# A change to a kernel

A Trainium2 kernel in raw Bass. Each change is traced through the code before it is run; then its result is given, and at the end why.

## The inputs

From the reference program:

~~~python
D_MODEL = 2048
BATCH = 1
SEQ = 256
DEPTH = 1
MEM_LEN = 256
MIX_W = D_MODEL
LRU_W = MIX_W // 4
LRU_BLOCKS = 4
LRU_CONV = 4
LRU_C = 8.0
ML_W = 3 * MIX_W // 8
ML_HEADS = 4
ML_DH = ML_W // ML_HEADS
ML_QKV_BLOCK = 4
ML_CONV = 4
ML_CHUNK = 128
MO_W = MIX_W - LRU_W - ML_W
MO_HEADS = 6
MO_DH = MO_W // MO_HEADS
MOBA_BLOCK = 256
MOBA_TOPK = 3
MOBA_Q_CHUNK = 16
XA_HEADS = 4
XA_DH = 128
XA_W = XA_HEADS * XA_DH
RMS_EPS = 1e-6
LN_EPS = 1e-5
NEG_INF = -1e30
SPLIT_SIZES = (LRU_W, LRU_W, ML_W, ML_W, ML_W, ML_HEADS, ML_HEADS, MO_W, MO_W, MO_W, MO_W)
IN_COLS = sum(SPLIT_SIZES)
SPLIT_POINTS = tuple(int(v) for v in np.cumsum(SPLIT_SIZES)[:-1])
DEPTH_2 = 2
GRID_W = 64
CTX_LEN = 256
N_MIXERS = 2
N_POOL_LAYERS = (DEPTH_2 + N_MIXERS - 1) // N_MIXERS
N_MLA_LAYERS = DEPTH_2 // N_MIXERS
POOL_WIDTH = D_MODEL
POOL_GROUPS = 4
POOL_GROUP_DIM = POOL_WIDTH // POOL_GROUPS
POOL_WINDOWS = (2, 4, 8, 16)
MLA_HEADS = 16
Q_LORA_RANK = 512
KV_LORA_RANK = 512
Q_BLOCK = 128
def setup_inputs(seed=0):
    out = dict(first_inputs(seed))
    for name, value in second_inputs(seed + 1).items():
        if name != "x":
            out[name + "_2"] = value
    return out
def setup_inputs(seed=0):
    import zlib
    import numpy as np
    out = dict(_drawn_inputs(seed))
    spreads = {}
    factors = {'mix_norm_g': 2.87,
     'lru_ba': 8.0,
     'lru_bx': 8.0,
     'ml_conv_b': 5.031,
     'ml_bi': 64.0,
     'ml_norm_g': 7.864,
     'xa_norm_g': 8.0,
     'mem_norm_g': 8.0,
     'ada_b_2': 3.274,
     'pool_b_grp_2': 8.0,
     'mla_q_norm_2': 3.429}
    for name, (base, spread) in spreads.items():
        noise = np.random.default_rng([zlib.crc32(name.encode()), seed]).standard_normal(out[name].shape)
        drawn = base * np.exp(spread * noise) if base else spread * noise
        out[name] = jnp.asarray(drawn.astype(out[name].dtype))
    for name, factor in factors.items():
        out[name] = (out[name] * factor).astype(out[name].dtype)
    return out
~~~

## The kernel

This version passes the check below. Parts that the changes do not touch are left out, as marked.

~~~python
from contextlib import ExitStack
import numpy as np
import concourse.bass as bass
from concourse import mybir
F32 = mybir.dt.float32
F32R = mybir.dt.float32r
ACT = mybir.ActivationFunctionType
ALU = mybir.AluOpType
AX = mybir.AxisListType
P = 128
T = 256
D = 2048
KD = D // P
GW = 512
KC = 4
# ... lines 16 to 28 left out
        self.width = width or tiles * P
        self.pack = pack
        self.half = half
        self.src = src
        self.dest = dest
        self.col0 = col0
        self.korder = korder or list(range(chunks))
# ... lines 36 to 41 left out
def plan(steps):
# ... lines 43 to 45 left out
    last = {}
    for p in steps:
        p.chunk0, p.tile0 = chunk, tile
# ... lines 49 to 54 left out
        if p.banks != banks:
            turn, banks = 0, p.banks
        if p.first is not None:
            turn = p.first
        for i in range(p.groups):
            for n in range(p.tiles):
                if p.banks == 2:
                    bank = 2 * (i % 2) + n // 2
                    count[p.freed[n]] += 1
                    p.bank[i, n], p.bank_wait[i, n] = bank, None if n % 2 else last.get(bank)
# ... lines 65 to 70 left out
                p.bank[i, n], p.bank_wait[i, n] = bank, last.get(bank)
# ... lines 72 to 106 left out
XAK, XAV = 32, 36
CT0 = 16
YT0 = 32
KT, KTOK = 67, 73
MIXED = [16 + n for n in range(16)] + [67, 68, 69, 70, 48, 49, 50, 51]
# ... lines 112 to 114 left out
class Steps:
    def __init__(self, sem, order):
        self.sem, self.order, self.done = sem, {key: n + 1 for n, key in enumerate(order)}, 0
        self.chain = None
    def inc(self, ins, *key):
        self.done += 1
        assert self.order[key] == self.done, (key, self.order[key], self.done)
        ins.then_inc(self.sem, 1)
        if self.chain:
            self.chain.wait_ge(self.sem, self.done)
    def wait(self, eng, *key):
        eng.wait_ge(self.sem, self.order[key])
def build(nc, a, out):
# ... lines 128 to 131 left out
    kv = Product("kv", wkv, 4, 2, 4, 1, "root1", half=1, dest=XAK, banks=5, by_token=(1,))
    win_a = Product("win_a", w_in, 4, 6, 4, 1, "root1", dest=LX, by_token=(4,))
    win_b = Product("win_b", w_in, 4, 1, 3, 1, "root1", dest=LX + 24, col0=6 * GW)
    win_c = Product("win_c", w_in, 4, 6, 4, 1, "root1", dest=MIXED, col0=3336, banks=4, by_token=(3,))
# ... lines 136 to 138 left out
    xo = Product("xo", wo, 1, 4, 4, 1, "add1", src="ps", dest=0, banks=6, first=1)
# ... lines 140 to 144 left out
    kr = Product("kr", mw_in, 1, 1, 1, 2, "copy2", dest=("kr", 0), col0=2 * GW, width=64, pack="twice", banks=6)
# ... lines 146 to 157 left out
    products = [kv, win_a, win_b, win_c, mixa, mixo, xq, xo] + pool_chain + [cq, mg01, mg2, ckv, kr, mg3]
# ... lines 159 to 163 left out
    def chunk_of(p, i, j):
        return p.chunk0 + (MO_ORDER.index((i, j)) if p is mo else p.chunks * i + j)
    ada = {win_a: 1, po: 2}
# ... lines 167 to 173 stand in the diff
              xq: {(0, 1): 2, (0, 3): 2}, xo: {(0, 0): 4},
              pu[3]: {(0, 2): 1, (0, 3): 1}, pu[0]: {(0, 0): 1, (0, 1): 1, (0, 2): 2, (0, 3): 2}}
    STRIP0, STRIP1, FIRST_ROWS = 24, 76, 64
    SPARSE[po] = {(i, j): 2 if (i, j) < (3, 2) else 0 for i in range(4) for j in range(4)}
    UNITS, unit = {}, 0
    for p in products:
        for key in [(p.name, i, j) for i in range(p.groups) for j in range(p.chunks)]:
            n = SPARSE[p].get(key[1:], 0) if p in SPARSE else ada.get(p, 0)
            UNITS[key] = list(range(unit, unit + n))
# ... lines 183 to 187 left out
    with ctx:
        def sb(name, shape, dt=F32):
            return ctx.enter_context(nc.sbuf_tensor(name, shape, dt))
        def sem(name):
            return ctx.enter_context(nc.semaphore(name))
        all_steps = []
        def steps(name, order):
            st = Steps(sem(name), order)
            all_steps.append((name, st))
            return st
        BIG = sb("big", [P, NB, T])
        BIGR = nc.alloc_sbuf_tensor_at("big_rounded", [P, NB, T], F32R, offset=nc.sbuf_base - NB * T * 4)
        XS_AT = nc.sbuf_base
        XS = sb("operand", [P, KD, 2, 2 * T], F32R)
        PS_AT = nc.sbuf_base
        PS = sb("operand_small", [P, KC, 2, 2 * T], F32R)
        XSF = nc.alloc_sbuf_tensor_at("scratch", [P, KD, 2, 2 * T], F32, offset=XS_AT)
        PSF = nc.alloc_sbuf_tensor_at("scratch_small", [P, KC, 2, 2 * T], F32, offset=PS_AT)
        RAW = sb("raw", [P, 2, KC, GW])
# ... lines 207 to 212 left out
        PV = sb("vectors", [P, 3 * P])
# ... lines 214 to 217 left out
        ident = sb("ident", [P, P])
        ones = sb("ones", [P, P])
        RST = sb("rstd", [P, T])
        small = sb("small", [P, 64])
# ... lines 222 to 228 left out
        raw_ready = [[sem(f"raw_ready{n}{h}") for h in range(2)] for n in range(2)]
        hi_ready, lo_ready, chunk_done, tile_done = sem("hi_ready"), sem("lo_ready"), sem("chunk_done"), sem("tile_done")
        dve_freed, act_freed = sem("bank_freed_dve"), sem("bank_freed_act")
        gate_ready, resid = sem("gate_ready"), sem("residual_step")
        heads_high = sem("heads_high")
        ada_loaded = [sem("ada_loaded0"), sem("ada_loaded1")]
        late_loaded = [sem(f"late_loaded{n}") for n in range(2)]
        ada_summed, rows_moved, rows_turned = sem("ada_summed"), sem("ada_rows_moved"), sem("ada_rows_turned")
        gate_rows_in = sem("gate_rows_in")
        ada_link = sem("ada_link")
        strips_done, strip_columns = sem("ada_strips_done"), sem("strip_columns")
# ... lines 240 to 245 stand in the diff
        tile = lambda t: BIG[:, t, :]
        def spare(n):
            return XSF[:, n // 2, n % 2, T:2 * T]
        SMALL = PSF[:, :, :, :].rearrange("p k a t -> p (k a t)")
        blockmask, mlmask = spare(19)[:, 0:P], spare(19)[:, P:2 * P]
# ... lines 251 to 269 stand in the diff
            u -= max(0, min(u, STRIP1) - STRIP0)
            return 4 * u if u <= 160 - (STRIP1 - STRIP0) else 640 - 4 * (STRIP1 - STRIP0) + 2 * (u - 160 + STRIP1 - STRIP0)
# ... lines 272 to 301 left out
        def act_high(act, p, i, j):
            c = chunk_of(p, i, j)
            slot = c % 2
            for h in range(2):
                act.wait_ge(raw_ready[slot][h], 16 * (c // 2 + 1))
                if c >= 2:
                    act.wait_ge(chunk_done, 2 * (c - 2) + h + 1)
# ... lines 309 to 312 left out
        def dve_low(dve, p, i, j, parts=(0, 1)):
            c = chunk_of(p, i, j)
            slot = c % 2
            for h in parts:
# ... lines 317 to 321 left out
                ins.then_inc(lo_ready, 1)
        def wait_tile(eng, p, i, n):
            if i in p.by_token:
                n |= 1
            if n < p.tiles - 1:
                eng.wait_ge(tile_done, p.tile0 + n + 1 + (p.tiles - 1) * i)
            else:
                eng.wait_ge(chunk_done, 2 * (chunk_of(p, i, p.chunks - 1) + 1))
# ... lines 330 to 349 left out
        def act_evac(act, p, i, only=None):
            for n in range(p.tiles) if only is None else [only]:
# ... lines 352 to 354 left out
                elif p.kind == "copy2":
# ... lines 356 to 358 left out
                    if p.dest[0] == "pool_u":
                        if p.dest[1] < 3:
                            act.wait_ge(split_lo, splits[f"pp{p.dest[1] + 1}"] + n + 1)
# ... lines 362 to 397 left out
                elif p.kind == "gate2":
                    wait_tile(act, p, i, n)
                    if p is pgate[2]:
                        act.wait_ge(split_lo, splits["pp0"] + 4)
# ... lines 402 to 410 left out
        def dve_evac(dve, p, i, only=None):
            for n in range(p.tiles) if only is None else [only]:
# ... lines 413 to 442 left out
                elif p.kind == "root1":
                    wait_tile(dve, p, i, n)
                    nc.vector.tensor_tensor(d, PB[p.bank[i, n]][:, 0:T], RM if p is kv else RST[:, :], ALU.mult).then_inc(dve_freed, 1)
# ... lines 446 to 559 left out
        def pe_block(pe, p, i, j, n, k):
            slot = (p.chunk0 + p.chunks * i + j) % 2
            bank = PB[p.bank[i, n]]
            kk = p.korder[j] * KC + k
            hi, lo = HI[:, slot, k, n * P:(n + 1) * P], LO[:, slot, k, n * P:(n + 1) * P]
            first, last = j == 0 and k == 0, j == p.chunks - 1 and k == KC - 1
            if p.seqs == 1:
                x, out_ = (XS if p.src == "xs" else PS)[:, kk, :, p.half * T:(p.half + 1) * T], own_half(p, bank, n)
                first = first and not (p.banks == 2 and n % 2)
            elif p.src == "mixed":
                x, out_ = PS[:, kk - 12] if kk >= 12 else XS[:, kk], bank[:, :]
            else:
                x, out_ = (XS if p.src == "xs" else PS)[:, kk], bank[:, :]
            if p is cq:
                x, out_ = XS[:, kk, :, 0:T + 2], bank[:, 0:T + 2]
            if p.two_sums:
                pe.matmul(bank[:, :].rearrange("p (s t) -> p s t", s=2), hi, x, start=first, stop=False, skip_group_check=True)
            else:
                pe.matmul(out_, hi, x[:, 0, :], start=first, stop=False, skip_group_check=True)
                pe.matmul(out_, hi, x[:, 1, :], start=False, stop=False, skip_group_check=True)
            return pe.matmul(out_, lo, x[:, 0, :], start=False, stop=last, skip_group_check=True)
        def pe_bank(pe, p, i, n):
            if p.bank_wait[i, n]:
                pe.wait_ge(freed[p.bank_wait[i, n][0]], p.bank_wait[i, n][1])
# ... lines 584 to 599 left out
        def pe_chunk(pe, p, i, j, slab=None, between=None):
            c = p.chunk0 + p.chunks * i + j
            for h in range(2):
# ... lines 603 to 606 left out
                for n in range(p.tiles):
# ... lines 608 to 613 left out
                    elif h == 1 and j == p.chunks - 1:
                        ins.then_inc(tile_done, 1)
# ... lines 616 to 619 left out
        def pe_rope_keys(pe):
            slot, bank = kr.chunk0 % 2, PB[kr.bank[0, 0]][:, :]
            pe_bank(pe, kr, 0, 0)
            for h in range(2):
                pe.wait_ge(lo_ready, 2 * kr.chunk0 + h + 1)
# ... lines 625 to 629 left out
                ins.then_inc(chunk_done, 1)
        def pe_modulation(pe, u):
            if in_strips(u):
                pe_strips(pe, u)
            else:
                pe_ada(pe, u // 8)
        def pe_half(pe, p, j, seq, tiles, last):
            c = p.chunk0 + j
            for h in range(2):
                pe.wait_ge(lo_ready, 2 * c + h + 1)
                for n in tiles:
                    if seq and h == 0 and j == 0:
                        pe_bank(pe, p, 0, n)
                    for k in (2 * h, 2 * h + 1):
                        slot, kk = c % 2, p.korder[j] * KC + k
                        hi, lo = HI[:, slot, k, n * P:(n + 1) * P], LO[:, slot, k, n * P:(n + 1) * P]
                        x, out_ = XS[:, kk, :, seq * T:(seq + 1) * T], PB[p.bank[0, n]][:, seq * T:(seq + 1) * T]
# ... lines 647 to 649 left out
                if last and n == p.tiles - 1:
                    ins.then_inc(chunk_done, 1)
        def pe_tile(pe, p, n):
            if n == 0:
                pe.wait_ge(lo_ready, 2 * p.chunk0 + 1)
            pe_bank(pe, p, 0, n)
            for k in range(KC):
                if n == 0 and k == 2:
                    pe.wait_ge(lo_ready, 2 * p.chunk0 + 2)
                ins = pe_block(pe, p, 0, 0, n, k)
            if n == p.tiles - 1:
                ins.then_inc(chunk_done, 2)
            else:
                ins.then_inc(tile_done, 1)
        def pe_value_tile(pe, p, m):
            slot, n = p.chunk0 % 2, 2 * m + 1
            pe_bank(pe, p, 0, n)
            values = lambda buf, k: buf[:, slot, k, :].rearrange("p (n d) -> p n d", d=P)[:, 1:4:2, :]
            for t in range(2):
                tokens, out_ = slice(P * (2 * m + t), P * (2 * m + t + 1)), PB[p.bank[0, n]][:, T * t:T * t + T]
# ... lines 670 to 673 left out
            if m:
                ins.then_inc(chunk_done, 2)
            else:
                ins.then_inc(tile_done, 1)
# ... lines 678 to 743 left out
        def load_rows(eng, rows, src, h, loaded):
            eng.dma_start(rows[:, h], src[h * P:(h + 1) * P, :]).then_inc(loaded[h], 16)
        def row_squares(act, rows, h, sums, loaded):
            act.wait_ge(loaded[h], 16)
# ... lines 748 to 764 left out
        def dve_operand(dve, n, first, last):
            def low(k):
                dve.wait_ge(xh_ready, n["xh0"] + k + 1)
                hf, hi, lo = hf_tile(n, k), n["dst"](k, 0).bitcast(F32), n["dst"](k, 1)
                if n["shift"] is None:
                    nc.vector.tensor_sub(lo, hf, hi).then_inc(xs_ready, 1)
                else:
                    nc.vector.scalar_tensor_tensor(lo, hf, n["shift"](k), hi, ALU.add, ALU.subtract).then_inc(xs_ready, 1)
# ... lines 773 to 804 left out
        sc_act = sem("silu_c_sigmoid")
# ... lines 806 to 814 left out
        root_table = sem("root_table")
        front_act = steps("front_act_steps", [("h0", k) for k in range(4)] + [("hm", q) for q in range(1, 4)]
# ... lines 817 to 819 left out
        SQF = [BIG[:, 64:68, :], BIG[:, 68:72, :], BIG[:, 40:44, :], BIG[:, 44:48, :]]
        four_of = lambda t0, q: BIG[:, t0 + 4 * q:t0 + 4 * q + 4, :]
# ... lines 822 to 828 stand in the diff
                    if i == 0:
                        front_dve.wait(pe, "lm", j)
                    pe_chunk(pe, kv, i, j, slab_after(kv, i, j))
# ... lines 832 to 846 left out
                            ins = pe.matmul(PB[6][:, 0:T], ones[:, :], SQF[0][:, k, :], start=k == 0, stop=k == 3)
                        front_pe.inc(ins, "rx")
# ... lines 849 to 862 stand in the diff
                        front_act.inc(ins, "h0", k)
                if name != "h0":
                    front_act.inc(ins, name, q)
            def squares(t0, q, name):
                front_act.inc(s(SQF[q], four_of(t0, q), ACT.Square), name, q)
            memory_high = lambda q: channels_high(1, CT0, "mem_g", q, mem_in, "hm" if q else "h0")
# ... lines 869 to 874 stand in the diff
            memory_high(3)
            squares(CT0, 0, "sm")
            act_high(act, kv, 0, 2)
# ... lines 878 to 883 stand in the diff
            front_pe.wait(act, "rm")
            front_act.inc(s(RM, PB[5][:, 0:T], ACT.Sqrt, bias=EPS, scale=1.0 / D), "rm")
            for j in range(4):
                act_high(act, kv, 1, j)
# ... lines 888 to 915 left out
        def dve_front(dve):
            v, st = nc.vector, front_dve
            dve_setup(dve)
            dve.wait_ge(vec_in, 16)
            def channels_low(half, t0, gain, q, high, name):
                if high != "h0":
                    front_act.wait(dve, high, q)
                for k in range(4):
                    if high == "h0":
                        front_act.wait(dve, "h0", k)
# ... lines 926 to 934 left out
            memory_low = lambda q: channels_low(1, CT0, "mem_g", q, "hm" if q else "h0", "lm")
            x_low = lambda q: channels_low(0, 0, "mix_g", q, "hx", "lx")
            memory_low(0)
            dve_low(dve, kv, 0, 0)
            memory_low(1)
            dve_low(dve, kv, 0, 1)
            memory_low(2)
            memory_low(3)
            dve_low(dve, kv, 0, 2)
# ... lines 944 to 949 stand in the diff
            assert place["c"] == CCOL and place["c_ctx"] == CCOL + 16
            setup.wait(dve, "silu")
# ... lines 952 to 954 left out
            for j in range(4):
                dve_low(dve, kv, 1, j)
                if j == 0:
                    dve_evac(dve, kv, 0)
                x_low(j)
                if j == 2:
                    dve.wait_ge(ident_in, 16)
# ... lines 962 to 987 left out
            dve_low(dve, win_c, 0, 0)
            dve_evac(dve, win_b, 0)
            dve_strip_columns(dve)
# ... lines 991 to 1003 stand in the diff
                sp_chunk(sp, kv, 1, q)
            sp_product(sp, win_a)
            sp_product(sp, win_b)
        ends = {"pe": sem("stage_end_pe"), "act": sem("stage_end_act"), "dve": sem("stage_end_dve")}
# ... lines 1008 to 1012 left out
                if other != me:
                    eng.wait_ge(ends[other], stages[me])
# ... lines 1015 to 1020 stand in the diff
            st.inc(v.reciprocal(t, t), "rec")
            st.wait(dve, "rec")
            st.inc(v.tensor_tensor(z, y, t, ALU.mult), "z")
            st.wait(dve, "z")
# ... lines 1025 to 1036 stand in the diff
        MW = spare(18)[:, 0:72].rearrange("p (n t o) -> p n t o", n=3, t=6)
        mw_in = sem("ml_w_in")
        gb = small[:, 56:58]
        CCOL = 32
        sp4, spt, spz, spz2 = small[:, 0:4], small[:, 4:8], small[:, 8:12], small[:, 12:16]
        xc, ra, ix, lq = (lambda b, n=n: spare(n + b) for n in (0, 4, 8, 12))
        gb_in = sem("gate_bias_in")
# ... lines 1044 to 1072 left out
            lru_dve.inc(v.scalar_tensor_tensor(sp4, spz, 2.0, spt, ALU.mult, ALU.add), "sp")
# ... lines 1074 to 1120 left out
        split_hi, split_lo = sem("split_high"), sem("split_low")
        splits = {}
# ... lines 1123 to 1129 left out
        def dve_split(dve, name, k, src, dst, hi):
            dve.wait_ge(split_hi, splits[name] + k + 1)
            nc.vector.tensor_sub(dst, src, hi.bitcast(F32)).then_inc(split_lo, 1)
        def rows(n):
            return spare(n)[0:4, :]
        rF, rY, rT, rZ, rZ2, rB, rE, rM = (rows(n) for n in (26, 27, 22, 23, 24, 28, 29, 30))
# ... lines 1136 to 1143 left out
        fg_in, sel_in, lw_in = sem("forget_rows_in"), sem("sel_in"), sem("lru_w_in")
        mg_dve = steps("mg_dve", [("f",), ("i",)] + [(n,) for n in l1p_names()] + [("fm",), ("lf",), ("b0",), ("b1",),
# ... lines 1146 to 1149 left out
        def act_rates(act):
            s = nc.scalar.activation
            mg_dve.wait(act, "bm")
# ... lines 1153 to 1156 left out
        def act_weights(act, h):
            mg_dve.wait(act, "t", h)
# ... lines 1159 to 1189 left out
        def dve_weights(dve):
            v, st = nc.vector, mg_dve
            mg_pe.wait(dve, "cols")
# ... lines 1193 to 1200 left out
        def pe_mgates(pe):
            mg_act.wait(pe, "s1")
            mg_dve.wait(pe, "qe")
# ... lines 1204 to 1439 left out
        def act_beside(act, c):
# ... lines 1441 to 1470 left out
            elif c == 5:
                act_silu(act, 5)
                mg_dve.wait(act, "f")
# ... lines 1474 to 1511 left out
        def dve_beside(dve, c):
# ... lines 1513 to 1531 left out
            elif c == 5:
# ... lines 1533 to 1536 left out
                dve_low(dve, win_c, 1, 2)
                for n in range(3, 9):
                    dve_blocks(dve, n)
            elif c == 6:
                for n in range(9, 18):
# ... lines 1542 to 1549 stand in the diff
            elif c == 9:
                dve_maxima(dve)
            elif c == 10:
# ... lines 1553 to 1601 left out
        def pe_middle(pe):
# ... lines 1603 to 1606 left out
            pe.wait_ge(split_lo, splits["lru"] + 4)
# ... lines 1608 to 1653 left out
        dist_in = sem("distances_in")
        scale_o = float(P) ** -0.5
# ... lines 1656 to 1671 stand in the diff
        cr_out = lambda h: PB[5] if h % 2 == 0 else PB[xq.bank[0, 0]]
        cr_operand = lambda h, part: PS[:, h, part, 0:T]
        def pe_cross_scores(pe, h):
# ... lines 1675 to 1678 left out
            cr_pe.inc(ins, "s", h)
        def pe_cross(pe):
            def turn(h):
                cr_dve.wait(pe, "nr", h, 1)
                if h >= 2:
                    cr_act.wait(pe, "pt", h - 2)
                for kt in range(2):
                    for qt in range(2):
                        ins = pe.transpose(cr_turned(h)[:, kt * T + qt * P:kt * T + (qt + 1) * P],
                                           CL(h)[:, qt, kt * P:(kt + 1) * P], ident[:, :])
                cr_pe.inc(ins, "t", h)
            def output(h):
                cr_act.wait(pe, "pt", h)
                if h >= 2:
                    pe.wait_ge(split_lo, splits["xo"] + h - 1)
                for kt in range(2):
                    ins = pe.matmul(cr_out(h)[:, 0:T], cr_v(h)[:, kt * P:(kt + 1) * P], CP(h)[:, kt, :],
# ... lines 1696 to 1714 stand in the diff
            def turned(h):
                cr_pe.wait(act, "t", h)
                if h >= 2:
                    cr_pe.wait(act, "o", h - 2)
                cr_act.inc(s(CP(h).rearrange("p a t -> p (a t)"), cr_turned(h)[:, :], ACT.Copy), "pt", h)
            def high(h):
                cr_pe.wait(act, "o", h)
                act_split(act, "xo", h, cr_out(h)[:, 0:T], cr_operand(h, 0))
# ... lines 1723 to 1735 stand in the diff
        def dve_cross(dve):
            v, st = nc.vector, cr_dve
            def maxima(h):
                m = cr_stat(h)
                cr_pe.wait(dve, "s", h)
                st.inc(v.tensor_reduce(m[:, 0:2], cr_scores(h)[:, :].rearrange("p (q t) -> p q t", q=2), AX.X, ALU.max), "mx", h)
                st.inc(v.tensor_scalar(m[:, 0:2], m[:, 0:2], -scale_o, None, ALU.mult), "nm", h)
            def probs(h):
                m = cr_stat(h)
                cr_act.wait(dve, "e", h, 1)
                st.inc(v.reciprocal(m[:, 2:4], m[:, 2:4]), "rs", h)
                for qt in range(2):
                    st.inc(v.tensor_scalar(CL(h)[:, qt, :], CL(h)[:, qt, :], m[:, 2 + qt:3 + qt], None, ALU.mult), "nr", h, qt)
            def low(h):
                dve_split(dve, "xo", h, cr_out(h)[:, 0:T], cr_operand(h, 1), cr_operand(h, 0))
            dve_evac(dve, xq, 0, 0)
            dve_evac(dve, xq, 0, 1)
            maxima(0)
# ... lines 1754 to 1768 stand in the diff
        mb_zz = steps("moba_z_dve", [("z", h) for h in range(6)])
        mb_pe = steps("moba_pe", [("v",), ("s", 0), ("s", 1), ("t", 0), ("s", 2), ("t", 1), ("o", 0),
                                  ("s", 3), ("t", 2), ("o", 1), ("s", 4), ("t", 3), ("o", 2), ("s", 5), ("t", 4), ("o", 3),
                                  ("t", 5), ("o", 4), ("o", 5)])
        mb_act = steps("moba_act", [("v",), ("e", 0, 0), ("e", 0, 1), ("pt", 0)]
                       + [x for h in range(1, 6) for x in (("e", h, 0), ("e", h, 1), ("pt", h))])
        mb_dve = steps("moba_dve", [x for h in range(6) for x in
                                    [("l", h), ("mx", h), ("nm", h)] + ([("o", h - 2)] if h >= 2 else [])
# ... lines 1777 to 1781 left out
        def pe_moba(pe, c):
# ... lines 1783 to 1793 left out
            def turn_probs(h):
                mb_dve.wait(pe, "nr", h, 1)
                if h:
                    mb_act.wait(pe, "pt", h - 1)
# ... lines 1798 to 1802 left out
            def output(h):
                mb_act.wait(pe, "pt", h)
                if h:
                    mb_dve.wait(pe, "o", h - 1)
                else:
                    mb_act.wait(pe, "v")
                for kt in range(2):
                    ins = pe.matmul(PB[7][:, 0:T], tile(MV[h])[:, kt * P:(kt + 1) * P], MP(h)[:, kt, :],
                                    start=kt == 0, stop=kt == 1)
                mb_pe.inc(ins, "o", h)
            if c == 0:
                pe.wait_ge(dve_freed, win_c.free0 + 24)
# ... lines 1815 to 1829 left out
        def act_moba(act, c):
# ... lines 1831 to 1834 left out
            def exponentials(h):
                mb_dve.wait(act, "nm", h)
                if h >= 2:
                    mb_pe.wait(act, "t", h - 2)
                for qt in range(2):
                    mb_act.inc(s(ML(h)[:, qt, :], ML(h)[:, qt, :], ACT.Exp, bias=mb_stat(h)[:, qt:qt + 1], scale=scale_o,
                                 accum_out=mb_stat(h)[:, 2 + qt:3 + qt]), "e", h, qt)
            def probs(h):
                mb_pe.wait(act, "t", h)
                if h >= 2:
                    mb_pe.wait(act, "o", h - 2)
                mb_act.inc(s(MP(h).rearrange("p a t -> p (a t)"), PB[6][:, :], ACT.Copy), "pt", h)
            if c == 0:
                act.wait_ge(dve_freed, win_c.free0 + 24)
# ... lines 1849 to 1868 left out
        def dve_moba(dve, c):
            v, st, sl = nc.vector, mb_dve, slopes(6)
            def maxima(h):
                mb_pe.wait(dve, "s", h)
                if h >= 2:
                    mb_pe.wait(dve, "t", h - 2)
                st.inc(v.scalar_tensor_tensor(ML(h), DIST, sl[h] / scale_o, PB[5][:, :].rearrange("p (q t) -> p q t", q=2),
                                              ALU.mult, ALU.add), "l", h)
                st.inc(v.tensor_reduce(mb_stat(h)[:, 0:2], ML(h), AX.X, ALU.max), "mx", h)
                st.inc(v.tensor_scalar(mb_stat(h)[:, 0:2], mb_stat(h)[:, 0:2], -scale_o, None, ALU.mult), "nm", h)
            def probs(h):
                mb_act.wait(dve, "e", h, 1)
                st.inc(v.reciprocal(mb_stat(h)[:, 2:4], mb_stat(h)[:, 2:4]), "rs", h)
                for qt in range(2):
                    st.inc(v.tensor_scalar(ML(h)[:, qt, :], ML(h)[:, qt, :], mb_stat(h)[:, 2 + qt:3 + qt], None, ALU.mult),
                           "nr", h, qt)
            def output(h):
                mb_pe.wait(dve, "o", h)
                st.inc(v.tensor_tensor(tile(MZ[h]), PB[7][:, 0:T], tile(MZ[h]), ALU.mult), "o", h)
# ... lines 1888 to 1910 left out
        def dve_mods(dve, l, turn):
            v = nc.vector
            dve.wait_ge(rows_turned, turn + 1)
            four_cols = lambda ap: ap.rearrange("p (b n) -> p b n", n=4)
            for w in range(2):
                v.tensor_tensor(four_cols(MODS[:, 2 + w, :]), turned(turn)[:, w, 0:4, :], four_cols(V[f"ada_b{l}"][:, 0:16]), ALU.add).then_inc(md, 1)
                v.tensor_tensor(four_cols(MODS[:, w, :]), turned(turn)[:, w, 4:8, :], four_cols(V[f"ada_b{l}"][:, 16:32]), ALU.add).then_inc(md, 1)
# ... lines 1918 to 1928 left out
        def dve_gates(dve, l, turn):
            v = nc.vector
            dve.wait_ge(rows_turned, turn + 1)
            four_cols = lambda ap: ap.rearrange("p (b n) -> p b n", n=4)
            for w in range(2):
                v.tensor_tensor(four_cols(MODS[:, 4 + w, :]), turned(turn)[:, w, 8:12, :], four_cols(V[f"ada_b{l}"][:, 32:48]), ALU.add).then_inc(md, 1)
# ... lines 1935 to 1950 left out
        def pe_mixo(pe):
# ... lines 1952 to 1954 left out
            for c in range(8):
                i, j = divmod(c, 2)
                if c < 2:
                    pe.wait_ge(split_lo, splits["mo"] + (2, 6)[c])
# ... lines 1959 to 1974 left out
        def pe_query_end(pe):
            c = xq.chunk0 + 3
            pe.wait_ge(lo_ready, 2 * c + 1)
# ... lines 1978 to 1980 left out
            ins.then_inc(chunk_done, 1)
            pe_modulation(pe, UNITS["xq", 0, 3][0])
            pe.wait_ge(lo_ready, 2 * c + 2)
            for n in range(4):
                for k in (2, 3):
                    ins = pe_block(pe, xq, 0, 3, n, k)
                ins.then_inc(chunk_done if n == 3 else tile_done, 1)
# ... lines 1988 to 1991 left out
        def act_mixo(act):
# ... lines 1993 to 2001 left out
            for c in range(8):
# ... lines 2003 to 2005 left out
                if c == 1:
                    act.wait_ge(split_lo, splits["mo"] + 6)
                    for h in range(2):
                        load_rows(act, CTX_ROWS, a["ctx_2"][0], h, ctx_rows_in)
                    for q in range(4):
                        act.dma_start(four_of(CT0, q), a["ctx_t"][:, 4 * q:4 * q + 4, :]).then_inc(ctx_in[q], 16)
# ... lines 2012 to 2020 left out
            for j in range(4):
# ... lines 2022 to 2024 left out
                if j == 1:
                    act.wait_ge(chunk_done, 2 * (mixo.chunk0 + 8))
                if j in (1, 2):
                    act_norm_high(act, norms["pre0c"], 4 * j - 4, 4 * j)
                if j == 3:
# ... lines 2030 to 2033 left out
                    s(small[:, 63:64], EPS, ACT.Exp).then_inc(exp_table, 1)
        def dve_mixo(dve):
# ... lines 2036 to 2076 left out
            ctx_dve.wait(dve, "rx")
            dve_low(dve, xo, 0, 0, (0,))
# ... lines 2079 to 2103 stand in the diff
            pe_half(pe, pu[3], 0, 1, (0, 1), False)
            sums(3)
# ... lines 2106 to 2111 left out
            if slab_after(pu[3], 0, 1) is not None:
                pe_modulation(pe, slab_after(pu[3], 0, 1))
            pe_pools(pe)
        def act_xo(act):
            def squares(i):
                for n in range(4):
                    k = 4 * i + n
                    act.wait_ge(dve_freed, xo.free0 + k + 1)
# ... lines 2120 to 2122 left out
            nc.scalar.activation(small[:, 63:64], EPS, ACT.Sqrt).then_inc(root_table, 1)
# ... lines 2124 to 2167 left out
        PADW = T + 16
        UPAD = flat[:, 64 * T:64 * T + 4 * 2 * PADW].rearrange("p (n s t) -> p n s t", n=4, s=2)
# ... lines 2170 to 2173 left out
        edges_in = sem("edge_factors_in")
# ... lines 2175 to 2185 left out
        def dve_pool(dve, g, n):
# ... lines 2187 to 2192 left out
            src, width = UPAD[:, n], PADW
# ... lines 2194 to 2204 left out
            last = "el"
            if g:
# ... lines 2207 to 2209 left out
                last = "er"
            st.wait(dve, last, g, n)
# ... lines 2212 to 2215 left out
        def act_pooled(act, g, n):
            pool_dve.wait(act, "p", g, n)
            if g < 3:
                act.wait_ge(chunk_done, 2 * (pg[g + 1].chunk0 + 1))
# ... lines 2220 to 2226 left out
        def act_gated(act, q):
            last = pg[0] if q == 3 else pgate[0]
            act.wait_ge(chunk_done, 2 * (last.chunk0 + last.chunks))
# ... lines 2230 to 2235 left out
        def act_pools(act):
# ... lines 2237 to 2277 left out
            nc.scalar.activation(small[:, 63:64], EPS, ACT.Sqrt).then_inc(root_table, 1)
# ... lines 2279 to 2398 left out
        def pe_po_half(pe, j, h, seqs):
            c = po.chunk0 + 4 * 3 + j
            pe.wait_ge(lo_ready, 2 * c + h + 1)
            for n in range(4):
                for k in (2 * h, 2 * h + 1):
                    slot, kk = c % 2, po.korder[j] * KC + k
# ... lines 2405 to 2444 left out
        def act_shift_columns(act, k0, k1):
            out_, shift = shift_of(k0, k1, 0)
# ... lines 2447 to 2449 left out
        def dve_shift_columns(dve, k0, k1):
            out_, shift = shift_of(k0, k1, 1)
# ... lines 2452 to 2702 left out
            post_pe.inc(pe.matmul(PB[5][:, T:2 * T], ones[:, :], tile(68), start=True, stop=True, skip_group_check=True), "kv")
# ... lines 2704 to 2749 left out
        before = lambda j, u, n: divmod(4 * j + u - n, 4)
        out_bank = lambda u: PB[6] if u == 3 else PB[4]
        def pe_pairs(pe):
# ... lines 2753 to 2776 left out
            def probs(a, u):
                la_dve.wait(pe, "nr", a, u)
                if u:
                    la_act.wait(pe, "pt", a, u - 1)
                elif a:
                    la_act.wait(pe, "pt", a - 1, 3)
                for kt in range(4):
                    ins = pe.transpose(PB[7][:, kt * P:(kt + 1) * P], PP[u % 2][:, kt * P:(kt + 1) * P], ident[:, :])
                la_pe.inc(ins, "t", a, u)
            def output(a, u):
                la_act.wait(pe, "pt", a, u)
                pe.wait_ge(act_freed, ukv[a].free_act0 + 2)
                if u in (1, 2):
                    la_dve.wait(pe, "o", a, u - 1)
                elif u == 0 and a:
                    la_dve.wait(pe, "o", a - 1, 2)
                for kt in range(4):
                    ins = pe.matmul(out_bank(u)[:, 0:P], v_of(a, u // 2)[:, kt, :], PPT[u % 2][:, kt * P:(kt + 1) * P],
                                    start=kt == 0, stop=kt == 3)
                la_pe.inc(ins, "o", a, u)
# ... lines 2797 to 2849 left out
        def act_pairs(act):
            s = nc.scalar.activation
            def exponentials(a, u):
                m = AST[:, 2 * (u % 2):2 * (u % 2) + 2]
                la_dve.wait(act, "nm", a, u)
                b, w = before(a, u, 2)
                if b >= 0:
                    la_pe.wait(act, "t", b, w)
                la_act.inc(s(PP[u % 2], PB[5 + u % 2][:, :], ACT.Exp, bias=m[:, 0:1], scale=mla_scale, accum_out=m[:, 1:2]),
                           "e", a, u)
# ... lines 2860 to 2910 left out
        def dve_pairs(dve):
            v, st = nc.vector, la_dve
            def maxima(a, u):
                m = AST[:, 2 * (u % 2):2 * (u % 2) + 2]
                la_pe.wait(dve, "s", a, u)
                st.inc(v.tensor_reduce(m[:, 0:1], PB[5 + u % 2][:, :], AX.X, ALU.max), "mx", a, u)
                st.inc(v.tensor_scalar(m[:, 0:1], m[:, 0:1], -mla_scale, None, ALU.mult), "nm", a, u)
            def probs(a, u):
                m = AST[:, 2 * (u % 2):2 * (u % 2) + 2]
                la_act.wait(dve, "e", a, u)
                st.inc(v.reciprocal(m[:, 1:2], m[:, 1:2]), "rs", a, u)
                st.inc(v.tensor_scalar(PP[u % 2], PP[u % 2], m[:, 1:2], None, ALU.mult), "nr", a, u)
            def output(a, u):
                h, qt = u // 2, u % 2
                la_pe.wait(dve, "o", a, u)
                st.inc(v.tensor_tensor(OT[:, h, qt * P:(qt + 1) * P], out_bank(u)[:, 0:P],
                                       BIG[:, GATES[2 * a + h], qt * P:(qt + 1) * P], ALU.mult), "o", a, u)
# ... lines 2928 to 3033 left out
        SQS = small[:, 4:12].rearrange("p (i h) -> p h i", h=2)
# ... lines 3035 to 3040 left out
        def pe_token_part(pe, i, j, h, n):
            slot = chunk_of(mo, i, j) % 2
# ... lines 3043 to 3100 left out
        def act_mo(act):
# ... lines 3102 to 3112 left out
            for h in range(2):
                act_squares(act, 3, h)
                end_dve.wait(act, "b", h)
                last = SQS[:, h, 3:4]
                end_act.inc(s(last, last, ACT.Sqrt, bias=RT[:, h:h + 1], scale=1.0 / D), "r", h)
        def dve_by_gates(dve, i, h):
            end_act.wait(dve, "q", i, h)
            cols = slice(GW * i, GW * (i + 1))
            nc.vector.tensor_tensor(halves(YT[:, h, cols]), halves(PB[mo.bank[i, h]][:, :]), GATE[i], ALU.mult).then_inc(dve_freed, 1)
        def dve_mo(dve):
# ... lines 3123 to 3133 left out
            for h in range(2):
# ... lines 3135 to 3138 left out
                for i in range(4):
                    cols = slice(GW * i, GW * (i + 1))
# ... lines 3141 to 3152 left out
        def sp_out(sp):
            for n in range(8):
                h, cols = n // 4, slice(GW * (n % 4), GW * (n % 4 + 1))
# ... lines 3156 to 3251 left out
~~~

## The check

Each version is built for the chip and then run in the instruction-level simulator with its race detector on. The run must end, and the outputs must be finite and agree with the reference within bounds. A version can fail by a data race, a semaphore race, a deadlock, NaN or inf, wrong values, a read of memory that it has not written, or a refusal by the build. The simulator fills memory that was never written with NaN and refuses most reads of bytes that still belong to an earlier tile.

## Change 1, to the kernel above

~~~diff
--- before.py
+++ after.py
@@ -167,7 +167,7 @@
     ada.update({p: 1 for p in pu})
     ada.update({p: 2 for p in pg + pgate + uq[1:]})
     ada.update({p: 1 for p in ukv[0:7]})
-    SPARSE = {win_c: {divmod(c, 4): 2 for c in range(1, 24, 2)},
+    SPARSE = {win_c: {divmod(c, 4): 2 for c in (1, 3, 5, 7, 9, 10, 13, 15, 17, 19, 21, 23)},
               mixa: {key: 2 for key in ((0, 1), (1, 0), (1, 1), (2, 0), (2, 1), (3, 1))},
               mixo: {(i, 1): 2 for i in range(4)},
               mg2: {(0, 1): 1, (0, 2): 1}, ckv: {(0, j): 2 for j in range(4)}, kr: {(0, 0): 1},
@@ -240,6 +240,8 @@
         freed = {"dve": dve_freed, "act": act_freed}
         ident_in, blocks_in, mask_in, vec_in = [sem(n + "_in") for n in ("ident", "blockmask", "mlmask", "vectors")]
         mem_in, x_in, ctx_in = [[sem(f"{n}_in{q}") for q in range(4)] for n in ("mem", "x", "ctx")]
+        mem_begin = [sem(f"mem_begin{h}_in") for h in range(2)]
+        vec_rest_in = sem("vectors_rest_in")
         ctx_rows_in = [sem(f"ctx_rows_in{h}") for h in range(2)]
         hf_ready, xh_ready, xs_ready = sem("normed"), sem("operand_high"), sem("operand_ready")
         out_done, md = sem("out_done"), sem("modulation_step")
@@ -251,19 +253,21 @@
         block = ctx.enter_context(nc.Block())
         narrow = lambda buf: buf.rearrange("p k (a n) -> p (k a) n", n=P)
         def sp_chunk(sp, p, i, j):
+            for h in range(2):
+                sp_chunk_half(sp, p, i, j, h)
+        def sp_chunk_half(sp, p, i, j, h):
             c = chunk_of(p, i, j)
             slot = c % 2
             cols = slice(p.col0 + p.stride * i, p.col0 + p.stride * i + p.width)
-            for h in range(2):
-                if c >= 2:
-                    sp.wait_ge(lo_ready, 2 * (c - 2) + h + 1)
-                if p is kr:
-                    src = p.w[8 * h * P:8 * (h + 1) * P, cols].rearrange("(k p) n -> p k n", p=P)
-                    sp.dma_start(narrow(RAW[:, slot, 2 * h:2 * h + 2, :])[:, :, 0:64], src).then_inc(raw_ready[slot][h], 16)
-                    continue
-                row = (p.korder[j] * KC + 2 * h) * P
-                src = p.w[row:row + 2 * P, cols].rearrange("(k p) n -> p k n", p=P)
-                sp.dma_start(RAW[:, slot, 2 * h:2 * h + 2, 0:p.width], src).then_inc(raw_ready[slot][h], 16)
+            if c >= 2:
+                sp.wait_ge(lo_ready, 2 * (c - 2) + h + 1)
+            if p is kr:
+                src = p.w[8 * h * P:8 * (h + 1) * P, cols].rearrange("(k p) n -> p k n", p=P)
+                sp.dma_start(narrow(RAW[:, slot, 2 * h:2 * h + 2, :])[:, :, 0:64], src).then_inc(raw_ready[slot][h], 16)
+                return
+            row = (p.korder[j] * KC + 2 * h) * P
+            src = p.w[row:row + 2 * P, cols].rearrange("(k p) n -> p k n", p=P)
+            sp.dma_start(RAW[:, slot, 2 * h:2 * h + 2, 0:p.width], src).then_inc(raw_ready[slot][h], 16)
         def in_strips(u):
             return STRIP0 <= u < STRIP1
         def links(u):
@@ -822,7 +826,7 @@
         operand_of = lambda half, q, part: XS[:, 4 * q:4 * q + 4, part, half * T:(half + 1) * T]
         def pe_front(pe):
             setup.wait(pe, "ones")
-            for n in range(33):
+            for n in range(27):
                 pe.matmul(PB[7][:, 0:P], ones[:, :], ones[:, :], start=True, stop=True, skip_group_check=True)
             for i in range(2):
                 for j in range(4):
@@ -849,14 +853,16 @@
             pe_product(pe, win_b)
         def act_front(act):
             s = nc.scalar.activation
-            act.dma_start(PV[:, :], a["vectors"]).then_inc(vec_in, 16)
-            act.dma_start(ident[:, :], a["ident"]).then_inc(ident_in, 16)
+            act.dma_start(PV[:, 0:32], a["vectors"][:, 0:32]).then_inc(vec_in, 16)
             setup.wait(act, "eps")
             s(small[:, 63:64], EPS, ACT.Sigmoid).then_inc(sc_act, 1)
             act.wait_ge(vec_in, 16)
             def channels_high(half, t0, gain, q, loaded, name):
-                act.wait_ge(loaded[q], 16)
+                if name != "h0":
+                    act.wait_ge(loaded[q], 16)
                 for k in range(4):
+                    if name == "h0" and k % 2 == 0:
+                        act.wait_ge(mem_begin[k // 2], 16)
                     ins = s(operand_of(half, q, 0)[:, k, :], tile(t0 + 4 * q + k), ACT.Copy,
                             scale=V[gain][:, 4 * q + k:4 * q + k + 1])
                     if name == "h0":
@@ -869,6 +875,8 @@
             x_high = lambda q: channels_high(0, 0, "mix_g", q, x_in, "hx")
             memory_high(0)
             act_high(act, kv, 0, 0)
+            act.dma_start(PV[:, 32:3 * P], a["vectors"][:, 32:3 * P]).then_inc(vec_rest_in, 16)
+            act.dma_start(ident[:, :], a["ident"]).then_inc(ident_in, 16)
             memory_high(1)
             act_high(act, kv, 0, 1)
             memory_high(2)
@@ -878,6 +886,7 @@
             for q in range(1, 4):
                 squares(CT0, q, "sm")
             act_high(act, kv, 0, 3)
+            act.wait_ge(vec_rest_in, 16)
             for v, name in enumerate(("c", "c_ctx")):
                 s(SC[:, v, :], V[name], ACT.Sigmoid).then_inc(sc_act, 1)
             s(small[:, 63:64], EPS, ACT.Sqrt).then_inc(root_table, 1)
@@ -944,6 +953,7 @@
             for q in range(1, 4):
                 add_squares("sm", "am", q)
             dve_low(dve, kv, 0, 3)
+            dve.wait_ge(vec_rest_in, 16)
             dve.wait_ge(sc_act, 3)
             setup.inc(v.tensor_tensor(SC[:, :, :], SC[:, :, :], PV[:, CCOL:CCOL + 32].rearrange("p (v k) -> p v k", v=2),
                                       ALU.mult), "silu")
@@ -991,13 +1001,14 @@
         def sp_front(sp):
             def load(t0, src, q, loaded):
                 sp.dma_start(four_of(t0, q), src[:, 4 * q:4 * q + 4, :]).then_inc(loaded[q], 16)
-            load(CT0, a["mem_t"], 0, mem_in)
-            sp_chunk(sp, kv, 0, 0)
+            for h in range(2):
+                sp.dma_start(BIG[:, CT0 + 2 * h:CT0 + 2 * h + 2, :], a["mem_t"][:, 2 * h:2 * h + 2, :]).then_inc(mem_begin[h], 16)
+                sp_chunk_half(sp, kv, 0, 0, h)
             load(CT0, a["mem_t"], 1, mem_in)
             sp_chunk(sp, kv, 0, 1)
             load(CT0, a["mem_t"], 2, mem_in)
+            sp_chunk(sp, kv, 0, 2)
             load(CT0, a["mem_t"], 3, mem_in)
-            sp_chunk(sp, kv, 0, 2)
             sp_chunk(sp, kv, 0, 3)
             for q in range(4):
                 load(0, a["x_t"], q, x_in)
@@ -1015,6 +1026,9 @@
         def l1p_names():
             return ["den", "rec", "z", "z2", "h17"] + [f"h{c}" for c in (15, 13, 11, 9, 7, 5, 3)] + ["l1p"]
         def dve_log1p(dve, st, y, t, z, z2, out_):
+            dve_log1p_begin(dve, st, y, t, z, z2)
+            dve_log1p_end(dve, st, t, z, z2, out_)
+        def dve_log1p_begin(dve, st, y, t, z, z2):
             v = nc.vector
             st.inc(v.tensor_scalar(t, y, 2.0, None, ALU.add), "den")
             st.wait(dve, "den")
@@ -1025,12 +1039,15 @@
             st.inc(v.tensor_tensor(z2, z, z, ALU.mult), "z2")
             st.wait(dve, "z2")
             st.inc(v.tensor_scalar(t, z2, 1.0 / 17, None, ALU.mult), "h17")
-            last = "h17"
-            for c in (15, 13, 11, 9, 7, 5, 3):
-                st.wait(dve, last)
-                last = f"h{c}"
-                st.inc(v.scalar_tensor_tensor(t, t, 1.0 / c, z2, ALU.add, ALU.mult), last)
-            st.wait(dve, last)
+            for last, c in ((17, 15), (15, 13), (13, 11)):
+                st.wait(dve, f"h{last}")
+                st.inc(v.scalar_tensor_tensor(t, t, 1.0 / c, z2, ALU.add, ALU.mult), f"h{c}")
+        def dve_log1p_end(dve, st, t, z, z2, out_):
+            v = nc.vector
+            for last, c in ((11, 9), (9, 7), (7, 5), (5, 3)):
+                st.wait(dve, f"h{last}")
+                st.inc(v.scalar_tensor_tensor(t, t, 1.0 / c, z2, ALU.add, ALU.mult), f"h{c}")
+            st.wait(dve, "h3")
             st.inc(v.scalar_tensor_tensor(out_, t, 1.0, z, ALU.add, ALU.mult), "l1p")
             st.wait(dve, "l1p")
         LW = SMALL[:, 0:8 * P].rearrange("p (b o) -> p b o", o=P)
@@ -1542,8 +1559,9 @@
                     dve_blocks(dve, n)
             elif c == 7:
                 mg_act.wait(dve, "exp")
-                dve_log1p(dve, mg_dve, rY, rT, rZ, rZ2, rZ)
+                dve_log1p_begin(dve, mg_dve, rY, rT, rZ, rZ2)
             elif c == 8:
+                dve_log1p_end(dve, mg_dve, rT, rZ, rZ2, rZ)
                 dve_forget(dve)
                 dve_lru_gates(dve, 0)
                 dve_lru_gates(dve, 1)
@@ -1656,16 +1674,16 @@
         AST = small[:, 46:56]
         HEADS = 4
         cr_pe = steps("cross_pe", [("s", h) for h in range(4)]
-                      + [("t", 0), ("t", 1), ("o", 0), ("t", 2), ("o", 1), ("t", 3), ("o", 2), ("o", 3)])
-        cr_act = steps("cross_act", [("e", 0, 0), ("e", 0, 1), ("e", 1, 0), ("e", 1, 1), ("pt", 0),
-                                     ("e", 2, 0), ("e", 2, 1), ("pt", 1), ("e", 3, 0), ("e", 3, 1), ("pt", 2), ("pt", 3)])
-        cr_dve = steps("cross_dve", [("mx", 0), ("nm", 0), ("mx", 1), ("nm", 1)]
+                      + [("t", 0), ("t", 1), ("o", 0), ("o", 1), ("t", 2), ("t", 3), ("o", 2), ("o", 3)])
+        cr_act = steps("cross_act", [("e", 0, 0), ("e", 0, 1), ("e", 1, 0), ("e", 1, 1),
+                                     ("e", 2, 0), ("e", 2, 1), ("pt", 0), ("e", 3, 0), ("e", 3, 1), ("pt", 1), ("pt", 2), ("pt", 3)])
+        cr_dve = steps("cross_dve", [(n, h) for h in range(3) for n in ("mx", "nm")]
                        + [x for h in range(4) for x in [("rs", h), ("nr", h, 0), ("nr", h, 1)]
-                          + ([("mx", h + 2), ("nm", h + 2)] if h < 2 else [])])
+                          + ([("mx", 3), ("nm", 3)] if h == 0 else [])])
         exp_table = sem("exp_table")
         cr_q, cr_k, cr_v = (lambda h: tile(40 + h)), (lambda h: tile(XAK + h)), (lambda h: tile(XAV + h))
-        cr_stat = lambda h: AST[:, 4 * (h % 2):4 * (h % 2) + 4]
-        CL = lambda h: BIG[:, 66 + 2 * (h % 2):68 + 2 * (h % 2), :]
+        cr_stat = lambda h: small[:, 20 + 4 * h:24 + 4 * h]
+        CL = lambda h: BIG[:, (66, 68, 50, 52)[h]:(68, 70, 52, 54)[h], :]
         CP = lambda h: BIG[:, 70 + 2 * (h % 2):72 + 2 * (h % 2), :]
         cr_scores = lambda h: PB[xq.bank[0, h]]
         cr_turned = lambda h: PB[6 + h % 2]
@@ -1696,19 +1714,20 @@
                                     start=kt == 0, stop=kt == 1)
                 cr_pe.inc(ins, "o", h)
             turn(0)
-            for h in range(HEADS):
-                if h + 1 < HEADS:
-                    turn(h + 1)
-                if h == 2:
-                    pe_modulation(pe, UNITS["xo", 0, 0][2])
-                output(h)
+            turn(1)
+            output(0)
+            output(1)
+            turn(2)
+            turn(3)
+            pe_modulation(pe, UNITS["xo", 0, 0][2])
+            output(2)
+            pe_xo_half(pe, 0, 0)
+            output(3)
         def act_cross(act):
             s = nc.scalar.activation
             def exponentials(h):
                 m = cr_stat(h)
                 cr_dve.wait(act, "nm", h)
-                if h >= 2:
-                    cr_pe.wait(act, "t", h - 2)
                 for qt in range(2):
                     cr_act.inc(s(CL(h)[:, qt, :], cr_scores(h)[:, qt * T:(qt + 1) * T], ACT.Exp, bias=m[:, qt:qt + 1], scale=scale_o,
                                  accum_out=m[:, 2 + qt:3 + qt]), "e", h, qt)
@@ -1723,13 +1742,13 @@
             prime(act, "cross", act_high)
             exponentials(0)
             exponentials(1)
+            exponentials(2)
             turned(0)
-            exponentials(2)
+            exponentials(3)
             turned(1)
-            exponentials(3)
             high(0)
+            high(1)
             turned(2)
-            high(1)
             turned(3)
             high(2)
             high(3)
@@ -1754,15 +1773,15 @@
             dve_evac(dve, xq, 0, 2)
             maxima(1)
             dve_evac(dve, xq, 0, 3)
+            maxima(2)
             probs(0)
-            maxima(2)
+            maxima(3)
             probs(1)
-            maxima(3)
             probs(2)
+            probs(3)
             low(0)
-            probs(3)
+            low(1)
             dve_low(dve, xo, 0, 0, (1,))
-            low(1)
             low(2)
             low(3)
         mb_z = steps("moba_z_act", [("z", h) for h in range(6)])
@@ -2079,25 +2098,26 @@
         xo_act = steps("xo_act_steps", [("s", k) for k in range(16)] + [("r",)] + [("x", q) for q in range(4)] + [("r1",)])
         xo_pe = steps("xo_pe", [("s", i) for i in range(4)] + [("r1",)])
         xo_dve = steps("xo_dve_steps", [(a, i) for i in range(4) for a in ("a2", "a1")] + [("r",)] + [("x", q) for q in range(1, 4)] + [("r1",)] + [("x1", k) for k in range(16)])
-        def pe_xo_chunk(pe, i):
-            for h in range(2):
-                pe.wait_ge(lo_ready, 2 * (xo.chunk0 + i) + h + 1)
-                if i == 0:
-                    pe.wait_ge(split_lo, splits["xo"] + 2 * h + 2)
-                for n in range(4):
-                    if h == 0:
-                        pe_bank(pe, xo, i, n)
-                    for k in (2 * h, 2 * h + 1):
-                        ins = pe_block(pe, xo, i, 0, n, k)
-                    if h and n < 3:
-                        ins.then_inc(tile_done, 1)
-                ins.then_inc(chunk_done, 1)
+        def pe_xo_half(pe, i, h):
+            pe.wait_ge(lo_ready, 2 * (xo.chunk0 + i) + h + 1)
+            if i == 0:
+                pe.wait_ge(split_lo, splits["xo"] + 2 * h + 2)
+            for n in range(4):
+                if h == 0:
+                    pe_bank(pe, xo, i, n)
+                for k in (2 * h, 2 * h + 1):
+                    ins = pe_block(pe, xo, i, 0, n, k)
+                if h and n < 3:
+                    ins.then_inc(tile_done, 1)
+            ins.then_inc(chunk_done, 1)
         def pe_xo(pe):
             def sums(i):
                 xo_dve.wait(pe, "a1", i)
                 xo_pe.inc(pe.matmul(PB[5][:, 0:T], ones[:, :], SQM[0], start=i == 0, stop=i == 3), "s", i)
             for i in range(4):
-                pe_xo_chunk(pe, i)
+                for h in range(2):
+                    if (i, h) != (0, 0):
+                        pe_xo_half(pe, i, h)
                 if i:
                     sums(i - 1)
             pe.wait_ge(xs_ready, norms["pre0c"]["xs0"] + 4)
~~~

### Trace

1. The diff, hunk by hunk.
 - `SPARSE[win_c]`: the two units of chunk 11 move to chunk 10.
 - New semaphores `mem_begin0/1`, `vectors_rest_in`.
 - `sp_chunk` is split into halves (RAW, `raw_ready`).
 - `pe_front`: 27 warm-up matmuls in PB[7] instead of 33.
 - `act_front`: PV loaded as 0:32 and 32:384, ident load later, memory tiles awaited in pairs.
 - `dve_front`: a wait on `vec_rest_in`.
 - `sp_front`: half loads, kv chunk (0,2) ahead of memory quarter 3.
 - `dve_log1p` is split over c == 7 and c == 8 (rT, rZ, rZ2).
 - Cross attention: step orders, `cr_stat` at small 20..35, `CL` at tiles 66, 68, 50, 52, a new issue order on PE, ACT and DVE.
 - `pe_xo_chunk` becomes `pe_xo_half`, with half (0,0) issued before `output(3)`.

2. SPARSE. The old set was 1,3,...,23, twelve chunks. The new set also has twelve. win_a takes units 0..23 (24 chunks at one each), so win_c still starts at 24. Chunk 9 holds units 32,33, chunk 10 now 34,35, and chunk 13 still 36,37. No unit number changes, only the place of 34,35, key (2,2) instead of (2,3). Consumers that print look up `UNITS`. The slab code is left out; nothing printed ties it to odd chunks.

3. `sp_chunk_half`. For c = 0 there is no wait; for c = 2 it waits `lo_ready >= 1` and then 2, as before. The `continue` for kr becomes `return` per half, so both halves still load. Counts on `raw_ready[slot][h]` remain 16 per chunk.

4. Memory quarter 0. Does anything still wait on `mem_in[0]`? `channels_high` now skips it for "h0", waiting `mem_begin[0]` at k = 0 and `mem_begin[1]` at k = 2. The loads write tiles 16,17 and 18,19, exactly those read at k = 0,1 and 2,3. DVE waits "h0", k, which ACT increments after its own wait, and ACT's `squares(CT0, 0, "sm")` follows on that engine. Each semaphore belongs to one DMA and reaches 16, which the Trainium skill's DMA page gives as the value meaning all the data landed. Closed.

5. Does loading quarter 3 behind kv(0,2) make a cycle? SP first needs `lo_ready >= 2`, from `dve_low(kv,0,0)`, which sits after `memory_low(0)` and before anything about quarter 3. kv(0,3) needs chunk 1's low, also before `memory_low(3)`. ACT's `act_high(kv,0,2)` comes after `memory_high(3)`, but SP does not wait for it before issuing quarter 3. No cycle.

6. PV. The assertion puts "c" at column 32 and "c_ctx" at 48. The early reader is `mem_g`, used with only `vec_in`. Its exact column is left out; the split at CCOL leaves exactly 32 columns in front, room for two 16-column gains, and `mix_g` is read later anyway. ACT waits `vec_rest_in` before V["c"], DVE before PV[:, 32:64]. Later readers on both engines follow. The ident load keeps its semaphore, with DVE waiting `ident_in` at j == 2. The visible reads are covered.

7. log1p. Begin performs den, rec, z, z2, h17, h15, h13, h11; end performs h9, h7, h5, h3, l1p. That is the order of `l1p_names()`. End's first wait is h11, then h9, h7, h5, then h3 before l1p. The c == 8 branch directly follows begin in the printed code, and `dve_forget` still comes after l1p. Rows rT, rZ, rZ2 live longer by one gap on DVE; a foreign writer of them between is not printed.

8. Cross step lists against issue. PE: t0,t1,o0,o1,t2,t3,o2,o3, equal to the list. ACT: e0,e1,e2,pt0,e3,pt1,pt2,pt3, equal. DVE: mx/nm 0,1,2, then probs0, mx3/nm3, probs1,2,3, equal. The assertion in `Steps.inc` holds.

9. Does the new order form a cycle? DVE `maxima(3)` follows `probs(0)`, which needs e(0,1), first on ACT. ACT `turned(0)` needs t0, from nr(0,1). `exponentials(3)` needs nm3, available after `probs(0)`. `turned(1)` needs t1 from probs(1). PE `output(1)` needs pt1. `high(0)`, `high(1)` need o0, o1, both before `turn(2)`. `turn(2)` needs nr(2,1) and pt0; `turn(3)` nr(3,1) and pt1. `output(2)` needs pt2 and `split_lo` +1, from low(0). All producers are earlier. `output(3)` needs +2, from low(1). No cycle.

10. The removed wait on t(h-2) in `exponentials`: with four separate `CL` buffers, e2 writes tiles 50,51 and e3 writes 52,53, while PE transposes 66..69. Stats take 20..23, 24..27, 28..31, 32..35, disjoint per head. CP still has two buffers: `turned(2)` waits o0 and `turned(3)` waits o1. Closed within the stage.

11. Is something live in tiles 50..53 or small 20..35? MIXED sends win_c outputs to 48..51, values for the mixers; those are consumed before the mo operands feed mixo. Tiles 32..43 hold XAK, XAV and cr_q. CTX_ROWS may lie near, but its placement is left out; its sums are finished by `ctx_dve.wait(dve, "rx")` before `dve_low(xo,0,0,(0,))`. Visible uses of small (0:16, 46:58, 63) avoid 20..35. The other definitions are left out, so a residual risk stays.

12. `pe_xo_half(0,0)` before `output(3)`. It waits the low of half 0 and `split_lo` +2, so PS[:,0] and PS[:,1] are complete; k = 0,1 reads only these. DVE issues low(1) before `dve_low(xo,0,0,(1,))`, and half 0's low belongs to `dve_mixo`. Do the banks collide? `output(3)` writes PB[xq.bank[0,0]], turned copies use PB[6] and PB[7]. xo has `first=1`, so its first four tiles begin one bank past 0; the six-bank mapping is left out. Even in the old code half 0 could run with `low(3)` still reading `cr_out(3)`, so these banks had already to be distinct. Scores 1..3 in them were last read by ACT before e3, and PE has passed nr(3,1). That orders the writes over the scores.

13. Counts in `pe_xo_half`: `chunk_done` once per half, `tile_done` for n = 0,1,2 when h = 1. `pe_xo` skips only (0,0), so both totals are unchanged. The name is bound by the time a block body calling it can run. The half-open accumulation sees only `output(3)` in another bank; the modulation unit comes before it.

14. Weighing: the order changes are consistent, the counts match and no cycle appears. The riskiest new access is the early xo half, closed by `split_lo` +2 and `first=1`; next come tiles 50..53 and small 20..35, resting partly on lines left out. The forecast is a pass.

Verdict before the run: it passes the check (chance of passing: 80 in 100).

### Result

The version passed the check.

## Why change 1 passed

A near version failed with a semaphore race:

~~~text
SemaphoreRace: Activation (I-1251) waits for semaphore $128 mem_in0 >= 16, which can be met by SP (I-55) (incremented it to 16) and also by SP (I-57) (incremented it to 32): on hardware the wait may pass after either.
~~~

From that version to this one:

~~~diff
--- before.py
+++ after.py
@@ -241,4 +241,6 @@
         ident_in, blocks_in, mask_in, vec_in = [sem(n + "_in") for n in ("ident", "blockmask", "mlmask", "vectors")]
         mem_in, x_in, ctx_in = [[sem(f"{n}_in{q}") for q in range(4)] for n in ("mem", "x", "ctx")]
+        mem_begin = [sem(f"mem_begin{h}_in") for h in range(2)]
+        vec_rest_in = sem("vectors_rest_in")
         ctx_rows_in = [sem(f"ctx_rows_in{h}") for h in range(2)]
         hf_ready, xh_ready, xs_ready = sem("normed"), sem("operand_high"), sem("operand_ready")
@@ -857,8 +859,9 @@
             act.wait_ge(vec_in, 16)
             def channels_high(half, t0, gain, q, loaded, name):
-                act.wait_ge(loaded[q], 16)
+                if name != "h0":
+                    act.wait_ge(loaded[q], 16)
                 for k in range(4):
-                    if name == "h0" and k == 2:
-                        act.wait_ge(loaded[q], 32)
+                    if name == "h0" and k % 2 == 0:
+                        act.wait_ge(mem_begin[k // 2], 16)
                     ins = s(operand_of(half, q, 0)[:, k, :], tile(t0 + 4 * q + k), ACT.Copy,
                             scale=V[gain][:, 4 * q + k:4 * q + k + 1])
@@ -873,5 +876,5 @@
             memory_high(0)
             act_high(act, kv, 0, 0)
-            act.dma_start(PV[:, 32:3 * P], a["vectors"][:, 32:3 * P]).then_inc(vec_in, 16)
+            act.dma_start(PV[:, 32:3 * P], a["vectors"][:, 32:3 * P]).then_inc(vec_rest_in, 16)
             act.dma_start(ident[:, :], a["ident"]).then_inc(ident_in, 16)
             memory_high(1)
@@ -884,5 +887,5 @@
                 squares(CT0, q, "sm")
             act_high(act, kv, 0, 3)
-            act.wait_ge(vec_in, 32)
+            act.wait_ge(vec_rest_in, 16)
             for v, name in enumerate(("c", "c_ctx")):
                 s(SC[:, v, :], V[name], ACT.Sigmoid).then_inc(sc_act, 1)
@@ -951,5 +954,5 @@
                 add_squares("sm", "am", q)
             dve_low(dve, kv, 0, 3)
-            dve.wait_ge(vec_in, 32)
+            dve.wait_ge(vec_rest_in, 16)
             dve.wait_ge(sc_act, 3)
             setup.inc(v.tensor_tensor(SC[:, :, :], SC[:, :, :], PV[:, CCOL:CCOL + 32].rearrange("p (v k) -> p v k", v=2),
@@ -1000,5 +1003,5 @@
                 sp.dma_start(four_of(t0, q), src[:, 4 * q:4 * q + 4, :]).then_inc(loaded[q], 16)
             for h in range(2):
-                sp.dma_start(BIG[:, CT0 + 2 * h:CT0 + 2 * h + 2, :], a["mem_t"][:, 2 * h:2 * h + 2, :]).then_inc(mem_in[0], 16)
+                sp.dma_start(BIG[:, CT0 + 2 * h:CT0 + 2 * h + 2, :], a["mem_t"][:, 2 * h:2 * h + 2, :]).then_inc(mem_begin[h], 16)
                 sp_chunk_half(sp, kv, 0, 0, h)
             load(CT0, a["mem_t"], 1, mem_in)
~~~

The place that could most easily have broken is the split of the first memory quarter into two DMAs. SP issues both without waiting for the first to land, and ACT needs tiles 16 and 17 before tiles 18 and 19. This version gives each load its own semaphore: `then_inc(mem_begin[h], 16)`, read by `act.wait_ge(mem_begin[k // 2], 16)` at k = 0 and k = 2.

The near version put both loads on `mem_in[0]` and waited for 16, then 32. The message names that wait: `mem_in0 >= 16` can be met by I-55, which brought it to 16, and also by I-57, which brought it to 32. The rule is in the message, and the DMA skill page gives the mechanism: a DMA's 16 is made of increments from engines that finish independently, so two DMAs in flight on one semaphore can fill the count before the first has fully landed. ACT could then read part of tiles 16 and 17 too early.

The vectors also shared one semaphore in the near version, `vec_in` at 16 and later 32. There the second DMA is issued by ACT after its own `act.wait_ge(vec_in, 16)`, so its increments come after those that DVE's printed `dve.wait_ge(vec_in, 16)` counts, and neither wait races. `vec_rest_in` removes that sharing, which was safe.

On a chip. No chip run of this version is shown, and a pass in the simulator leaves that open.

The trace in hindsight. The forecast was right. Step 4 decided it: one DMA per semaphore, each wait at the full 16. Step 6 closed the vectors likewise.

False: step 12, "Scores 1..3 in them were last read by ACT before e3". `exponentials(3)` itself reads `cr_scores(3)`. The conclusion stands, because `turn(3)` waits for nr(3,1), and DVE issues that only after waiting for e(3,1).

Recounted: twelve SPARSE chunks in both versions, 24 units each; the ACT, PE and DVE cross lists match the issue order.

Step 2 rested on left-out slab code, step 6 on the unprinted column of `mem_g`, step 7 on unprinted writers of the rows, step 11 on unprinted placements, step 12 on the six-bank map. The pass settles these for the simulator's check only.

To carry over. When one load is split into several DMAs so that a consumer can start early, check that each part awaited separately has its own semaphore, unless the later DMA is issued only after a wait for the earlier one's full count, or after every waiter for the earlier count has passed.
